# A change to a kernel

A Trainium2 kernel in raw Bass. Each change is traced through the code before it is run; then its result is given, and at the end why.

## The inputs

From the reference program:

~~~python
D_MODEL = 1024
BATCH = 1
SEQ = 256
DEPTH = 4
N_MIXERS = 3
ROPE_THETA = 500000.0
EPS = 1e-6
Q_BLOCK = 128
MASK_VALUE = -1e30
A_HEADS = 8
A_HEAD_DIM = D_MODEL // A_HEADS // 2
A_V_DIM = 2 * A_HEAD_DIM
A_ROT = A_HEAD_DIM // 4
B_HEADS = 16
B_Q_RANK = 384
B_KV_RANK = 256
B_NOPE = 64
B_ROPE = 32
B_V = 64
C_GROUPS = ((128, 1), (512, 4), (2048, 16))
C_HEADS = 16
C_HEAD_DIM = 64
C_ROT = C_HEAD_DIM // 4
C_BLOCK = 64
FFN_DIM = -(-8 * D_MODEL // (3 * 256)) * 256
N_A = (DEPTH + 2) // 3
N_B = (DEPTH + 1) // 3
N_C = DEPTH // 3
DEPTH_2 = 2
POOL_GROUPS = 4
POOL_GROUP_DIM = 64
POOL_WINDOWS = (2, 4, 8, 16)
D_POOL = POOL_GROUPS * POOL_GROUP_DIM
D_CONV = 256
CONV_WIDTH = 31
N_HEADS = 8
N_KV_HEADS = 2
HEAD_DIM = 64
D_ATTN = N_HEADS * HEAD_DIM
D_KV = N_KV_HEADS * HEAD_DIM
IDX_HEADS = 8
IDX_DIM = 64
TOPK_MAX = 256
ROPE_THETA_2 = 10000.0
N_BRANCH = 3
D_IN = sum(IN_SIZES)
D_FF = 2816
FFN_CONV_WIDTH = 3
LN_EPS = 1e-5
DEEPNORM_ALPHA = (2 * DEPTH_2) ** 0.25
def setup_inputs(seed=0):
    out = dict(first_inputs(seed))
    for name, value in second_inputs(seed + 1).items():
        if name != "x":
            out[name + "_2"] = value
    return out
def setup_inputs(seed=0):
    import zlib
    import numpy as np
    out = dict(_drawn_inputs(seed))
    spreads = {}
    factors = {'final_norm': 2.731,
     'a_subln': 2.762,
     'b_q_norm': 8.0,
     'b_kv_norm': 7.553,
     'b_in_2': 5.649,
     'conv_dw_b_2': 8.0,
     'conv_ln_g_2': 8.0,
     'conv_ln_b_2': 21.382,
     'ffn_dw_b_2': 6.285,
     'pool_scale_2': 4.004}
    for name, (base, spread) in spreads.items():
        noise = np.random.default_rng([zlib.crc32(name.encode()), seed]).standard_normal(out[name].shape)
        drawn = base * np.exp(spread * noise) if base else spread * noise
        out[name] = jnp.asarray(drawn.astype(out[name].dtype))
    for name, factor in factors.items():
        out[name] = (out[name] * factor).astype(out[name].dtype)
    return out
~~~

## The kernel

This version passes the check below. Parts that the changes do not touch are left out, as marked.

~~~python
import math
from contextlib import ExitStack
import numpy as np
import concourse.bass as bass
from concourse import mybir
F32 = mybir.dt.float32
F32R = mybir.dt.float32r
I32 = mybir.dt.int32
ALU = mybir.AluOpType
ACT = mybir.ActivationFunctionType
AX = mybir.AxisListType
P = 128
T = 256
NT = T // P
D = 1024
KT = D // P
# ... lines 17 to 24 left out
HD = 64
# ... lines 26 to 37 left out
SWAP_16 = [*range(16, 32), *range(16)]
# ... lines 39 to 58 left out
B_FIRST, B_WO = 6, 20
# ... lines 60 to 111 left out
        self.index, self.loads, self.slot = index, loads, index % SLOTS
# ... lines 113 to 117 left out
def build(nc, t, stages=99):
    with ExitStack() as ctx:
# ... lines 120 to 127 left out
        hT = sb("hT", [P, KT, T])
# ... lines 129 to 131 left out
        sq = sb("sq", [P, KT, T])
        pres = sb("pres", [P, 6 * T])
        rots = sb("rots", [P, 4 * T])
        tab = sb("tab", [P, 6, T])
# ... lines 136 to 142 left out
        rs = sb("rs", [P, 16])
# ... lines 144 to 158 left out
        with ExitStack() as area:
            Q = sb("Q", [P, 6144], where=area)
            K = sb("K", [P, 6144], where=area)
            V = sb("V", [P, 6144], where=area)
# ... lines 163 to 200 left out
        pre = [pres[:, 2 * T * i:2 * T * (i + 1)] for i in range(3)]
# ... lines 202 to 216 left out
        rawB = V[:, 4608:4608 + 3 * T].rearrange("p (m n) -> p m n", n=T)
        latB = hT[:, 0:2, :]
        tabB = hT[:, 4:6, :]
        kr = hT[:, 6, :]
# ... lines 221 to 271 left out
        rs_ready = sem("rs_ready")
# ... lines 273 to 280 left out
        gains_landed = {"sq": sem("gains_landed_sq"), "Z": sem("gains_landed_z")}
# ... lines 282 to 287 left out
        kr_ready = sem("kr_ready")
# ... lines 289 to 292 left out
        lat_squares = sem("lat_squares")
        lat_vars = sem("lat_vars")
        lat_std = sem("lat_std")
        lat_ready = sem("lat_ready")
# ... lines 297 to 300 left out
        dve_step = sem("dve_step")
# ... lines 302 to 405 left out
        def _(pe):
# ... lines 407 to 417 left out
            def close(ins, *what):
                n_done[0] += 1
                ins.then_inc(pe_done, 1)
                for w in what:
                    w.done = n_done[0]
# ... lines 423 to 437 left out
            def parts(u, width):
                return view(width)(w_hi[u.slot]), view(width)(w_lo[u.slot])
# ... lines 440 to 444 left out
            def tiles(outs, w, cols, src, k=KT, gate=None, halved=False):
                for j in range(k):
                    if halved and j == k // 2:
                        pe.wait_ge(lo_ready, 1)
                    if gate is not None:
                        pe.wait_ge(h_ready, gate + j + 1)
                    s = [x[:, j, :] for x in src]
                    for m, (o, c) in enumerate(zip(outs, cols)):
                        mm = product(o, [x[:, j, c:c + P] for x in w], s, j == 0 and m == 0, j == k - 1)
                return mm
            def halves(bank):
                return [banks[bank][:, 0:T], banks[bank][:, T:2 * T]]
# ... lines 457 to 507 left out
            def norm_sums():
# ... lines 509 to 513 left out
            def norm_spread():
# ... lines 515 to 610 left out
            def first_by_tokens(u, gate, at):
                w, held = parts(u, 256), []
                for tt in range(NT):
# ... lines 614 to 616 left out
                    for n, k in enumerate(SPLIT_TILES):
                        if n % 2 == 0:
                            pe.wait_ge(h_ready, gate + (KT * tt + n) // 2 + 1)
# ... lines 620 to 668 left out
            def wo(name, l, tag, bank0, src_items=None, src=h, between=None):
                base = None if src_items else count(h_ready, 4) - 4
                def ready(n, i):
# ... lines 672 to 681 left out
            def ffn(name_up, name_down, l, tag, in_tokens=None):
                gate = count(h_ready, KT) - KT
# ... lines 684 to 728 left out
                def ready(n, i):
# ... lines 730 to 736 left out
            def attn_a(i):
                l = i // 3
                gate = count(h_ready, KT) - KT
# ... lines 740 to 772 left out
                def turn_back(pair):
                    pe.wait_ge(head_scaled, count(head_scaled))
                    if pair and A_OUT_BANK[pair - 1] == A_OUT_BANK[pair]:
                        pe.wait_ge(h_ready, gate + KT + pair)
# ... lines 777 to 781 left out
                def between(t):
# ... lines 783 to 790 left out
                    if t == A_WO:
                        pe.wait_ge(h_ready, gate + KT + 2)
                for n, (kind, pair) in enumerate(A_UNITS):
                    u = next_unit(block_loads("a_w_qkv", l, 1024 * "qkv".index(kind) + 256 * pair))
                    w = parts(u, 256)
                    x = open_item(n % 2)
                    x.pre = n % 3
                    if n == 0:
                        close(tiles(halves(x.bank), w, (0, P), h, gate=gate, halved=i == 0), x, u)
                    for half in range(2):
                        if kind == "v":
                            mm = token_major(halves(x.bank)[half], w, slice(0, 256), half)
                        elif n:
                            mm = tiles([halves(x.bank)[half]], w, (half * P,), h)
                        if half and n:
                            close(mm, x, u)
                        if (n, half) == (1, 1):
                            norm_sums()
                        if (n, half) == (2, 0):
                            norm_spread()
# ... lines 811 to 818 left out
            def attn_b(i):
                gate = count(h_ready, KT) - KT
                rot0 = count(rot_ready, 8) - 8
                us, raw_items, xs = [], [], []
# ... lines 823 to 859 left out
                def between(t):
                    if t == B_STATS:
                        pe.wait_ge(lat_squares, count(lat_squares, 3))
                        stat.append(open_item(4, released=False))
                        stats(4, 0, sq, range(3))
                        close(stats(4, 2, sq, range(3, 5)), stat[0])
# ... lines 866 to 869 left out
                        close(spread(7, T, 2, rs_heads), stat[1])
                    if t in B_SCORES_AT:
                        scores(B_SCORES_AT[t])
                    for hd, bank in B_TURN_AT.get(t, ()):
                        turn(hd, bank)
                    if t in B_VALUES_AT:
                        values(B_VALUES_AT[t])
                wa = rows_of("b_w_a", 0)
                for n in range(3):
                    if n < 2:
                        u = next_unit(block_loads("b_w_a", 0, 256 * n))
                    else:
# ... lines 882 to 890 stand in the diff
                wq = rows_of("b_w_qb", 0)
                lat = (lat_hi, lat_lo)
                slot = B_FIRST
                lat0 = count(lat_ready, 5) - 5
                def next_item():
                    x = open_item(len(xs) % 3)
                    xs.append(x)
                    return x
                for kind, n in B_UNITS:
                    if kind == "q":
                        u = next_unit([(lambda s, z=z: s[:, 0:1152].rearrange("p (k n) -> p k n", n=384)[:, :, 192 * z:192 * z + 192],
                                        wq[:, :, n * 384 + 192 * z:n * 384 + 192 * z + 192]) for z in range(2)])
                        w = [x[:, 0:1152].rearrange("p (k n) -> p k n", n=384) for x in (w_hi[u.slot], w_lo[u.slot])]
                        pe.wait_ge(lat_ready, lat0 + 3)
                        for m in range(2):
                            x = next_item()
                            x.pre = 2 * n + m
# ... lines 908 to 914 left out
                            between(slot)
                            slot += 1
                    else:
                        u = next_unit(deep_loads("b_w_kvb", 0, 0, n * 1024))
                        w = parts(u, 1024)
                        pe.wait_ge(lat_ready, lat0 + 5)
                        for m in range(4):
                            x = next_item()
                            for hh in range(2):
                                col = (2 * m + hh) * P
                                for j in range(2):
                                    mm = product(halves(x.bank)[hh], [y[:, j, col:col + P] for y in w],
# ... lines 927 to 929 left out
                            if m % 2:
                                between(slot)
                                slot += 1
# ... lines 933 to 943 left out
                        between(slot)
                        slot += 1
                    us.append(u)
                for name, what in (("units", us), ("raw", raw_items), ("q", q_items), ("k", k_items), ("v", v_items), ("S", S),
# ... lines 948 to 955 left out
            def attn_c(i):
                gate = count(h_ready, KT) - KT
                rot0 = count(rot_ready, 8 * C_GROUPS) - 8 * C_GROUPS
                us, xs, vs = [], [], {}
                S, TT, O = {}, {}, []
# ... lines 961 to 1038 left out
            def mix(l):
                gate = count(h_ready, KT) - KT
# ... lines 1041 to 1234 left out
        def _(sp):
            sp.dma_start(xrows, t["x"][0].rearrange("(t p) n -> p t n", p=P)).then_inc(x_landed, 16)
            def load(u, loads):
                for dst, src in loads:
                    sp.dma_start(dst(raw[u.slot]), src).then_inc(landed[u.slot], 16)
# ... lines 1240 to 1247 left out
            while n < len(units):
                u = units[n]
                if n == SLOTS:
# ... lines 1251 to 1255 left out
                    for (a, b, col) in ((0, P, Z_V), (P, P + 8, Z_WI)):
                        sp.dma_start(brow[0:1, :, a:b], t["b_in_2"][:, col:col + b - a].unsqueeze(0)).then_inc(consts_landed, 16)
# ... lines 1258 to 1291 left out
        def _(pool):
# ... lines 1293 to 1301 left out
            def split_hidden():
                def step(j, at, n, i=None):
                    k = tiles_before + n + 1
                    pool.wait_ge(product_ready, k if i is None else i * 3 + k)
                    gp.tensor_copy(hid_hi[:, at], hT[:, j, :]).then_inc(hid_step, 1)
# ... lines 1307 to 1316 left out
            def add_squares():
                pool.wait_ge(squares_ready, added[0])
                pool.wait_ge(h_ready, added[1])
                gp.tensor_tensor(sq[:, 0:4, :], sq[:, 0:4, :], sq[:, 4:8, :], ALU.add).then_inc(squares_added, 1)
                pool.wait_ge(squares_added, added[2] + 1)
                gp.tensor_tensor(sq[:, 0:2, :], sq[:, 0:2, :], sq[:, 2:4, :], ALU.add).then_inc(squares_added, 1)
                added[2] += 2
            for kind, arg in phases():
# ... lines 1325 to 1333 left out
                if kind == "B":
                    seen_b += 1
                    pool.wait_ge(kr_ready, seen_b)
                    gp.tensor_copy(kT[64:96, 0:B_HEADS, :],
                                   kr[64:96, :].unsqueeze(1).to_broadcast([32, B_HEADS, T])).then_inc(kr_spread, 1)
# ... lines 1339 to 1373 left out
        def _(act):
            tally = {}
            fn = nc.scalar.activation
# ... lines 1377 to 1381 left out
            def freed(x):
                act.wait_ge(bank_free[x.bank], x.free)
            def free(ins, x):
                ins.then_inc(bank_free[x.bank], 1)
            def round_unit(slot, nth, i=None, step=0):
                act.wait_ge(landed[slot], 32 * nth if i is None else i * (32 * step) + 32 * nth)
                nc.scalar.copy(w_hi[slot][:], raw[slot][:]).then_inc(hi_ready, 1)
# ... lines 1389 to 1396 left out
            def refill(u, i=None):
                if i is None and u.index + SLOTS >= total[0]:
                    return
                done(u, i)
                round_unit(u.slot, u.index // SLOTS + 2, i, u.span // SLOTS)
# ... lines 1402 to 1426 left out
            def second():
                act.wait_ge(angles_ready, 2)
                fn(tabd[:, 1, :], red, ACT.Sin)
                fn(tabd[:, 0, :], scr, ACT.Sin, scale=-1.0, bias=eps[:, 2:3]).then_inc(sines_ready, 1)
            def rms(source, at, ordered):
                freed(items["start"][1])
                for j, x in enumerate(source):
                    freed(x)
                    for k in (2 * j, 2 * j + 1):
                        fn(ordered(h_hi[:, k, :], False), ordered(xT[:, k, :], True), ACT.Identity,
# ... lines 1437 to 1441 left out
                for j in range(4):
                    s = slice(2 * j, 2 * j + 2)
                    fn(ordered(sq[:, s, :], False), ordered(xT[:, s, :], True), ACT.Square).then_inc(squares_ready, 1)
                if late:
                    refill(late.pop())
                else:
                    round_unit(2, 1)
            def norm_deviation():
                deviation(items[norm[0]][0], ((0, 2, D),))
            def whole_deviation(x, n, e, out):
                done(x)
                free(fn(out, banks[x.bank][:, 0:T], ACT.Sqrt, scale=1.0 / n, bias=eps[:, e:e + 1]), x)
            def deviation(s, spans, e=0):
                done(s)
                for a, b, n in spans:
                    ins = fn(std[:, a:b], banks[s.bank][:, a:b], ACT.Sqrt, scale=1.0 / n, bias=eps[:, e:e + 1])
                free(ins, s)
            norm = [None]
            def pair_of(x):
                return banks[x.bank][:].rearrange("p (m n) -> p m n", m=2)
            def attn_a(i):
# ... lines 1463 to 1467 left out
                def evict(n):
# ... lines 1469 to 1471 left out
                    if kind == "v":
                        for tt in range(NT):
                            ins = fn(vA[:, tt, 256 * pair:256 * pair + 256], pair_of(x)[:, tt, :], ACT.Identity,
                                     scale=rs[:, tt:tt + 1], bias=eps[:, 3:4])
                        free(ins, x)
                    else:
                        before = [r for r, m in enumerate(rotations) if m < n and xs[m].pre == x.pre]
                        if before:
                            act.wait_ge(rot_ready, rotated + before[-1] + 1)
                        free(fn(pre[x.pre][:], banks[x.bank][:], ACT.Copy, scale=HD ** -0.5 if kind == "q" else 1.0), x)
                for t_ in range(A_WO + 8):
                    n, half = t_ // 2, t_ % 2
                    if t_ == 3:
                        norm_deviation()
# ... lines 1486 to 1495 left out
                    if t_ in A_SCORES_AT:
                        hd = A_SCORES_AT[t_]
                        for z, s in enumerate(S[hd]):
                            act.wait_ge(negmax_ready, count(negmax_ready))
                            for tt in range(NT):
                                k = 2 * z + tt
                                ins = fn(expoA[hd % 4][:, k * T:(k + 1) * T], banks[s.bank][:, tt * T:(tt + 1) * T], ACT.Exp,
# ... lines 1503 to 1505 left out
                    if t_ in A_SUMS_AT:
# ... lines 1507 to 1510 left out
                        fn(sq[:, 4:6, :], pair_of(O[g]), ACT.Square).then_inc(head_squares, 1)
                    if t_ in A_NORM_AT:
# ... lines 1513 to 1515 left out
                        fn(std_heads[:, c], std_heads[:, c], ACT.Sqrt, scale=1.0 / P, bias=eps[:, 0:1]).then_inc(head_std, 1)
                    if t_ in A_OUT_AT:
# ... lines 1518 to 1520 left out
                        fn(o_hi[:, 2 * g:2 * g + 2, :], pair_of(b), ACT.Identity, scale=subg[:, l:l + 1],
# ... lines 1522 to 1524 left out
                    elif half and n < len(A_UNITS) + 3:
                        refill(wo_units[n - len(A_UNITS)])
                late.append(wo_units[3])
            def attn_b(i):
                us, raw_items, q, k, v, S, TT, O, stat = (items[i, name] for name in ("units", "raw", "q", "k", "v", "S", "T", "O",
                                                                                     "stat"))
                wo_units = items[(i, "wo"), "units"][0]
                gain = ROW["b_q_norm"]
                rotated = count(rot_ready, 8) - 8
                def high_part(n, m):
                    j = gain + 2 * n + m
                    fn(lat_hi[:, 2 * n + m, :], pair_of(raw_items[n])[:, m, :], ACT.Identity, scale=pcol[:, j:j + 1],
# ... lines 1537 to 1546 stand in the diff
                high_part(1, 0)
                refill(us[1])
                done(raw_items[2])
                fn(sq[:, 4, :], pair_of(raw_items[2])[:, 0, :], ACT.Square).then_inc(lat_squares, 1)
                free(nc.scalar.copy(rawB[:, 1:3, :], pair_of(raw_items[2])), raw_items[2])
                refill(us[2])
                act.wait_ge(lat_vars, 1)
                fn(std_heads[:, 0:4], std_heads[:, 0:4], ACT.Sqrt, bias=eps[:, 0:1]).then_inc(lat_std, 1)
                count(rs_ready, 2)
                slot = B_FIRST
                def softmax(t_):
                    for hd, bank in B_TURN_AT.get(t_, ()):
                        if hd >= 4:
                            act.wait_ge(pe_done, TT[hd - 4].used)
                        done(TT[hd])
                        free(nc.scalar.copy(expoBT[hd % 4], banks[bank][:]), TT[hd])
                    if t_ in B_SCORES_AT:
                        pair = B_SCORES_AT[t_]
                        for e, s in enumerate(S[pair]):
                            hd = 2 * pair + e
                            act.wait_ge(negmax_ready, count(negmax_ready))
                            for tt in range(NT):
                                ins = fn(expoB[hd % 8][:, tt * T:(tt + 1) * T], banks[s.bank][:, tt * T:(tt + 1) * T], ACT.Exp,
                                         bias=negmax[hd % 4][:, tt:tt + 1], accum_out=esum[hd % 4][:, tt:tt + 1])
                            free(ins, s)
                    if t_ in B_VALUES_AT and B_VALUES_AT[t_] % 2:
                        g = B_VALUES_AT[t_] // 2
                        done(O[g])
                        nc.scalar.copy(h_hi[:, 2 * g:2 * g + 2, :], pair_of(O[g])).then_inc(hi_part, 1)
# ... lines 1576 to 1579 left out
                for n, (kind, m) in enumerate(B_UNITS):
                    if kind == "q":
                        for z in (2 * m, 2 * m + 1):
                            x = q[z]
                            done(x)
                            if z == 2:
                                act.wait_ge(kr_ready, 1)
                            if z >= 3:
                                act.wait_ge(rot_ready, rotated + z - 2)
                            free(fn(pre[z % 3][0:96, :], banks[x.bank][0:96, :], ACT.Copy,
# ... lines 1590 to 1594 left out
                            softmax(slot)
                            slot += 1
                            if z % 2:
                                refill(us[3 + n])
                    else:
                        for z in range(4 * m, 4 * m + 4):
                            evict_k(z)
                            if z % 2:
                                softmax(slot)
                                slot += 1
# ... lines 1605 to 1609 left out
                        softmax(slot)
                        slot += 1
                for t_ in range(B_WO, B_WO + 8):
                    softmax(t_)
# ... lines 1614 to 1616 left out
            def attn_c(i):
                us, xs = items[i, "units"], items[i, "x"]
                S, TT, O = items[i, "S"], items[i, "T"], items[i, "O"]
# ... lines 1620 to 1623 left out
                def evict(n):
# ... lines 1625 to 1627 left out
                    if kind == "v":
                        for tt in range(NT):
                            ins = fn(vC[:, quad % 2, tt, g, :], pair_of(x)[:, tt, :], ACT.Identity,
                                     scale=rs[:, tt:tt + 1], bias=eps[:, 3:4])
                        free(ins, x)
                    else:
                        before = [r for r, m in enumerate(rotations) if m < n and xs[m].pre == x.pre]
                        if before:
                            act.wait_ge(rot_ready, rotated + before[-1] + 1)
                        free(fn(pre[x.pre][:], banks[x.bank][:], ACT.Copy, scale=-HD ** -0.5 if kind == "q" else 1.0), x)
                for n in range(len(C_UNITS) + 4):
                    for half in range(2):
                        t_ = 2 * n + half
                        if t_ == 4:
                            norm_deviation()
# ... lines 1643 to 1653 left out
                        if t_ - 1 in C_SCORES_AT:
                            pair, tt = C_SCORES_AT[t_ - 1]
                            for e in range(2):
                                hd = 2 * pair + e
                                freed(S[pair, tt][e])
                                p = expoC[hd % 4][:, 512 * tt:512 * (tt + 1)]
                                fn(p, p, ACT.Exp, scale=-1.0, bias=negmax[hd % 4][:, tt:tt + 1],
                                   accum_out=esum[hd % 4][:, tt:tt + 1]).then_inc(exp_ready, 1)
                        if t_ in C_VALUES_AT and C_VALUES_AT[t_] % 2:
# ... lines 1663 to 1665 left out
                            nc.scalar.copy(out, pair_of(O[g]).rearrange("p m (c u) -> p m c u", c=4)).then_inc(hi_part, 1)
# ... lines 1667 to 1674 left out
            def ffn(tag, before):
                head, body, tail = items[tag, "up"]
                def step(j, n, u, x, i=None):
# ... lines 1678 to 1680 left out
                    fn(pre[j][:, 0:T], pre[j][:, 0:T], ACT.Silu).then_inc(gate_ready, 1)
# ... lines 1682 to 1694 left out
            def ln(tag, source, last):
# ... lines 1696 to 1715 left out
                def round_rows(tt):
                    for at, j in enumerate(SPLIT_TILES[::2]):
# ... lines 1718 to 1721 left out
                        else:
                            act.wait_ge(h_ready, items["gate", k] + 4 * tt + at - 1)
# ... lines 1724 to 1748 left out
            def mix(l):
# ... lines 1750 to 1758 left out
                def evict(kind):
# ... lines 1760 to 1771 left out
                    elif kind in M_TURNED:
# ... lines 1773 to 1775 left out
                        offset(lambda m: pre[x.pre][:, m * T:(m + 1) * T], x, (B_KI, B_QI, B_QI + 2, B_K, B_Q, B_Q + 2)[k],
                               tiles=2 if k else 1, scale=-HD ** -0.5 if kind in ("q0", "q1") else 1.0)
# ... lines 1778 to 1781 left out
                for t_ in range(2 * len(M_UNITS)):
# ... lines 1783 to 1792 left out
                    if M_CLN_AT.get(t_) == 1:
                        act.wait_ge(centred, count(centred))
                        fn(sq[:, 0:2, :], conv_y[:], ACT.Square).then_inc(squares_ready, 1)
# ... lines 1796 to 1805 left out
                    if M_VALUES_AT.get(t_, 0) % 2:
                        g = M_VALUES_AT[t_] // 2
                        done(O[g])
                        nc.scalar.copy(attn_hi[:, 2 * g:2 * g + 2, :], pair_of(O[g])).then_inc(hi_part, 1)
# ... lines 1810 to 1825 left out
                    if t_ == 43:
                        fn(gates[:, 8:16, :], gates[:, 8:16, :], ACT.Sigmoid).then_inc(gates_ready, 1)
                    if t_ == 44:
                        fn(gates[:, 16:22, :], gates[:, 16:22, :], ACT.Sigmoid).then_inc(gates_ready, 1)
                def round_part(m):
                    act.wait_ge(to_split, count(to_split))
                    nc.scalar.copy(h_hi[:, 2 * m:2 * m + 2, :], hT[:, 2 * m:2 * m + 2, :]).then_inc(hi_part, 1)
# ... lines 1833 to 1839 left out
            def ffn2(tag, l, before):
                head, body, tail = items[tag, "up"]
                w, b = ROW["ffn_dw_w_2"] + l * FCW * 44 + 2 * 44, ROW["ffn_dw_b_2"] + l * 44
                def step(n, j, u, x, i=None):
# ... lines 1844 to 1854 left out
                    fn(pre[j][:, 0:T], pre[j][:, 0:T], ACT.Silu).then_inc(gate_ready, 1)
# ... lines 1856 to 1865 left out
            for kind, arg in phases():
                if kind == "lambda":
                    act.wait_ge(lam_sums, 1)
                    fn(lame[:], lams[:], ACT.Exp).then_inc(lam_exps, 1)
# ... lines 1870 to 1888 left out
        def _(dve):
# ... lines 1890 to 1898 left out
            def freed(x, i=None):
                dve.wait_ge(bank_free[x.bank], x.free if i is None else i * x.step_free + x.free)
            def free(ins, x):
                ins.then_inc(bank_free[x.bank], 1)
            def link(ins, behind=0):
                steps[0] += 1
                ins.then_inc(dve_step, 1)
                if steps[0] > behind:
                    dve.wait_ge(dve_step, steps[0] - behind)
            def rest(slot, nth, i=None, step=0):
                dve.wait_ge(hi_ready, nth if i is None else i * step + nth)
                v_.tensor_tensor(w_lo[slot][:], raw[slot][:], w_hi[slot][:].bitcast(F32), ALU.subtract).then_inc(lo_ready, 1)
# ... lines 1911 to 1918 left out
            def add_squares():
                n = count(squares_added, 2) - 1
                dve.wait_ge(squares_ready, count(squares_ready, 4))
                v_.tensor_tensor(sq[:, 0:4, :], sq[:, 0:4, :], sq[:, 4:8, :], ALU.add).then_inc(squares_added, 1)
                dve.wait_ge(squares_added, n)
                v_.tensor_tensor(sq[:, 0:2, :], sq[:, 0:2, :], sq[:, 2:4, :], ALU.add).then_inc(squares_added, 1)
            def refill(u, i=None):
                if i is None and u.index + SLOTS >= total[0]:
                    return
                rest(u.slot, u.index + SLOTS + 1, i, u.span)
# ... lines 1929 to 1966 left out
            def lambdas():
                dve.wait_ge(lam_landed, 16 * 8)
                for n in range(2):
                    ins = v_.tensor_tensor(lamp[:, 2 * n:2 * n + 2, :], lamv[:, 4 * n:4 * n + 2, :],
# ... lines 1971 to 2050 left out
            def spread_out(dst, table=None):
                b = items[norm[0]][1]
                done(b)
                r = banks[b.bank][:, 0:T]
                if table is None:
                    free(v_.tensor_copy(dst, r), b)
                else:
                    free(v_.tensor_tensor(dst, table, r.unsqueeze(1).to_broadcast([P, 2, T]), ALU.mult), b)
                freed(b)
# ... lines 2060 to 2070 left out
            def rotate(n, x, r, dst, cos, sin, i=None, lo=0, hi=P, tiles=2, ready=rot_ready):
# ... lines 2072 to 2082 left out
                v_.tensor_tensor(dst, dst, r3, ALU.add).then_inc(ready, 1)
            def swap_rotate(x, dst, cos, sin, swap, lo=0, hi=P, tiles=2, ready=rot_ready):
                w = tiles * T
                freed(x)
                shape = [hi - lo, tiles, T]
                def wide(tb):
                    return tb[lo:hi, :].unsqueeze(1).to_broadcast(shape)
                swaps[0] += 1
                p, r = pre[x.pre][lo:hi, 0:w], rot[swaps[0] % 2][lo:hi, 0:w]
                p3, r3 = (a.rearrange("p (m n) -> p m n", m=tiles) for a in (p, r))
                v_.stream_shuffle(r, p, swap).then_inc(swapped, 1)
                v_.tensor_tensor(dst, p3, wide(cos), ALU.mult)
                dve.wait_ge(swapped, 2 * swaps[0] - 1)
                v_.tensor_tensor(r3, r3, wide(sin), ALU.mult).then_inc(swapped, 1)
                dve.wait_ge(swapped, 2 * swaps[0])
                v_.tensor_tensor(dst, dst, r3, ALU.add).then_inc(ready, 1)
            swaps = [0]
            def attn_a(i):
# ... lines 2101 to 2108 left out
                def difference(hd):
                    e = expoA[hd % 4]
                    rec = [erec[(2 * hd + z) % 4] for z in range(2)]
                    for z in range(2):
                        freed(S[hd][z])
                        link(v_.reciprocal(rec[z][:], esum[(2 * hd + z) % 4][:]))
                    link(v_.tensor_scalar(rec[1][:], rec[1][:], neglam[:, l:l + 1], None, ALU.mult))
# ... lines 2116 to 2118 left out
                    link(ins)
                    for tt in range(NT):
                        e0, e1 = e[:, tt * T:(tt + 1) * T], e[:, 512 + tt * T:512 + (tt + 1) * T]
                        ins = v_.scalar_tensor_tensor(e0, e1, rec[1][:, tt:tt + 1], e0, ALU.mult, ALU.add)
                    ins.then_inc(probs_ready, 1)
                def sums(g):
                    dve.wait_ge(head_squares, count(head_squares))
                    v_.tensor_reduce(std_heads[:, 4 * g:4 * g + 4], sq[:, 4:6, :].rearrange("p m (t n) -> p (m t) n", t=NT), AX.X,
                                     ALU.add).then_inc(head_sums, 1)
                def scale_out(g):
                    o = O[g]
                    b = banks[o.bank][:].rearrange("p (m n) -> p m n", n=P)
                    v_.tensor_tensor(scaled.rearrange("p (m n) -> p m n", n=P), b,
                                     rs_heads[:, 4 * g:4 * g + 4].unsqueeze(2).to_broadcast([P, 4, P]),
                                     ALU.mult).then_inc(head_scaled, 1)
                def split(g):
                    b = items[i, "out"][g]
                    dve.wait_ge(hi_part, count(hi_part))
                    hi, lo = o_hi[:, 2 * g:2 * g + 2, :], oA_lo[:, 2 * g:2 * g + 2, :]
                    v_.scalar_tensor_tensor(lo, banks[b.bank][:].rearrange("p (m n) -> p m n", m=2), subg[:, l:l + 1],
                                            hi.bitcast(F32), ALU.mult, ALU.subtract).then_inc(h_ready, 1)
                for t_ in range(A_WO + 8):
# ... lines 2141 to 2145 left out
                    if half == 0 and n:
                        if n == 2:
                            deviations()
                            spread_out(hT[:, 0:2, :], tab[:, 0:2, :])
                        for r in (0, 1) if n == 2 else (n - 1,):
                            if n > 1 and r < len(A_UNITS) and A_UNITS[r][0] != "v":
                                kind, pair = A_UNITS[r]
                                m = 2 * pair + (KT if kind == "k" else 0)
                                swap_rotate(xs[r], qT[:, m:m + 2, :], hT[:, 0, :], hT[:, 1, :], SWAP_8)
                    if t_ in A_SUMS_AT:
                        sums(A_SUMS_AT[t_])
                    if t_ in A_NORM_AT:
# ... lines 2158 to 2160 left out
                        link(v_.reciprocal(rs_heads[:, c], std_heads[:, c]))
# ... lines 2162 to 2170 left out
            def attn_b(i):
                us, raw_items, q, S, O, stat = (items[i, name] for name in ("units", "raw", "q", "S", "O", "stat"))
                wo_units = items[(i, "wo"), "units"][0]
                gain = ROW["b_q_norm"]
                def low_part(n, m, x):
                    j = 2 * n + m
                    if m == 0:
                        dve.wait_ge(hi_part, count(hi_part, 2 - n))
                    ins = v_.scalar_tensor_tensor(lat_lo[:, j, :], banks[x.bank][:, m * T:(m + 1) * T], pcol[:, gain + j:gain + j + 1],
                                                  lat_hi[:, j, :].bitcast(F32), ALU.mult, ALU.subtract)
                    ins.then_inc(lat_ready, 1)
# ... lines 2182 to 2186 left out
                def normalise(pair):
                    for e, s in enumerate(S[pair]):
                        hd = 2 * pair + e
                        freed(s)
                        link(v_.reciprocal(erec[hd % 4][:], esum[hd % 4][:]))
                        for tt in range(NT):
                            p = expoB[hd % 8][:, tt * T:(tt + 1) * T]
                            ins = v_.tensor_scalar(p, p, erec[hd % 4][:, tt:tt + 1], None, ALU.mult)
                        ins.then_inc(probs_ready, 1)
                def split(g):
                    dve.wait_ge(hi_part, count(hi_part))
                    free(v_.tensor_tensor(h_lo[:, 2 * g:2 * g + 2, :], banks[5][:].rearrange("p (m n) -> p m n", m=2),
# ... lines 2199 to 2210 stand in the diff
                v_.scalar_tensor_tensor(std_heads[:, 2:4], banks[s.bank][:, 2:4], 1.0 / B_KVR, rs_heads[:, 4:6], ALU.mult,
                                        ALU.mult).then_inc(lat_vars, 1)
                dve.wait_ge(lat_std, 1)
# ... lines 2214 to 2219 stand in the diff
                                            banks[b.bank][:, T:2 * T], ALU.mult, ALU.mult).then_inc(to_split, 1)
                free(v_.tensor_tensor(tabB, tab[:, 2:4, :], banks[b.bank][:, 0:T].unsqueeze(1).to_broadcast([P, 2, T]), ALU.mult), b)
                for j in (3, 4):
# ... lines 2223 to 2236 stand in the diff
                    if t_ in B_SCALE_AT:
# ... lines 2238 to 2258 stand in the diff
                source[:] = items[i, "wo"], None
            def attn_c(i):
                us, xs = items[i, "units"], items[i, "x"]
                S, TT, O = items[i, "S"], items[i, "T"], items[i, "O"]
                wo_units = items[(i, "wo"), "units"][0]
                def mask_scores(pair, tt):
                    for e, s in enumerate(S[pair, tt]):
                        hd = 2 * pair + e
                        if tt == 0 and hd >= 4:
                            for it in TT[hd - 4]:
                                done(it)
                        done(s)
# ... lines 2271 to 2273 left out
                def scale(hd):
                    link(v_.reciprocal(erec[hd % 4][:], esum[hd % 4][:]))
# ... lines 2276 to 2279 left out
                for n in range(len(C_UNITS) + 4):
                    for half in range(2):
                        t_ = 2 * n + half
                        if half == 0 and n:
# ... lines 2284 to 2286 left out
                            if n == 3:
                                spread_out(hT[:, 0:2, :], tab[:, 4:6, :])
                            for r in (0, 1, 2) if n == 3 else (n - 1,):
                                if n > 2 and r < len(C_UNITS) and C_UNITS[r][1] != "v":
                                    quad, kind, g = C_UNITS[r]
                                    dst = (qC if kind == "q" else kC)[:, quad % 2, g, :, :]
                                    swap_rotate(xs[r], dst, hT[:, 0, :], hT[:, 1, :], SWAP_8)
                        if t_ in C_SCORES_AT:
                            if t_ == min(C_SCORES_AT):
                                dve.wait_ge(cmask_landed, 16)
                                link(v_.tensor_scalar(cmask, cmask, -1.0, None, ALU.mult))
# ... lines 2298 to 2303 left out
                        if t_ in C_VALUES_AT and C_VALUES_AT[t_] % 2:
                            g = C_VALUES_AT[t_] // 2
                            dve.wait_ge(hi_part, count(hi_part))
                            hi, lo = (x[:, 2 * g:2 * g + 2, :].rearrange("p m (u c) -> p m c u", c=4) for x in (o_hi, o_lo))
                            src = banks[O[g].bank][:].rearrange("p (m c u) -> p m c u", m=2, c=4)
                            free(v_.tensor_tensor(lo, src, hi.bitcast(F32), ALU.subtract), O[g])
                late.append(wo_units[3])
                source[:] = items[i, "wo"], None
            def ffn(tag, before):
                head, body, tail = items[tag, "up"]
                g0 = count(gate_ready, FT) - FT
                def step(j, n, u, x, i=None):
                    done(x, i)
                    free(v_.tensor_tensor(pre[j].rearrange("p (m n) -> p m n", m=2),
                                          banks[x.bank][:].rearrange("p (m n) -> p m n", m=2),
                                          hT[:, 4, :].unsqueeze(1).to_broadcast([P, 2, T]), ALU.mult), x)
# ... lines 2320 to 2325 left out
                    v_.tensor_tensor(hT[:, j, :], pre[j][:, T:2 * T], pre[j][:, 0:T], ALU.mult).then_inc(product_ready, 1)
                refill(head[0][0])
                deviations()
                spread_out(hT[:, 4, :])
# ... lines 2330 to 2339 left out
            def ln(tag, last):
# ... lines 2341 to 2343 left out
                if folded:
                    where = "sq"
                    dve.wait_ge(gains_landed["sq"], 48)
# ... lines 2347 to 2349 left out
                else:
                    where = "sq"
                    dve.wait_ge(gains_landed["sq"], 48 + 16 * n)
                def scale_rows(tt):
# ... lines 2354 to 2358 left out
                    else:
                        xs = add_tokens(2 * tt), add_tokens(2 * tt + 1)
                        freed(xs[1])
# ... lines 2362 to 2406 left out
            def mix(l):
# ... lines 2408 to 2451 left out
                def convolve():
                    dve.wait_ge(glu_ready, l + 1)
                    cw, cb = ROW["conv_dw_w_2"] + l * CONV_W * 2, ROW["conv_dw_b_2"] + 2 * l
                    for j in range(CONV_W):
                        for m in range(2):
# ... lines 2457 to 2460 left out
                            else:
                                ins = v_.scalar_tensor_tensor(y, hh, wj, y, ALU.mult, ALU.add)
# ... lines 2463 to 2520 left out
                def merge(kind, m):
# ... lines 2522 to 2529 left out
                    if kind != "pool_out":
                        freed(x)
                        ins = v_.tensor_tensor(dst, dst, tmp, ALU.add)
# ... lines 2533 to 2536 left out
                def split(m):
                    dve.wait_ge(hi_part, count(hi_part))
                    s = slice(2 * m, 2 * m + 2)
                    v_.tensor_tensor(h_lo[:, s, :], hT[:, s, :], h_hi[:, s, :].bitcast(F32), ALU.subtract).then_inc(h_ready, 1)
# ... lines 2541 to 2599 left out
            def ffn2(tag, l, before):
# ... lines 2601 to 2605 left out
                def step(n, j, u, x, i=None):
# ... lines 2607 to 2617 left out
                    for m, tile in ((0, 0), (1, 22)):
# ... lines 2619 to 2621 left out
                        ins = v_.scalar_tensor_tensor(o[:, 2:], b[:, :T - 2], col(w + tile + n), o[:, 2:], ALU.mult, ALU.add)
                    free(ins, x)
                    refill(u, i)
                def make(j, n, i):
# ... lines 2626 to 2629 left out
                    v_.tensor_tensor(hT[:, j, :], pre[j][:, 0:T], pre[j][:, T:2 * T], ALU.mult).then_inc(product_ready, 1)
# ... lines 2631 to 2674 left out
def constants():
# ... lines 2676 to 2699 left out
    tab = np.stack([ca, sa, cb, sb_, ca[:, order], sa[:, order]], 1)
# ... lines 2701 to 2732 left out
~~~

## The check

Each version is built for the chip and then run in the instruction-level simulator with its race detector on. The run must end, and the outputs must be finite and agree with the reference within bounds. A version can fail by a data race, a semaphore race, a deadlock, NaN or inf, wrong values, a read of memory that it has not written, or a refusal by the build. The simulator fills memory that was never written with NaN and refuses most reads of bytes that still belong to an earlier tile.

## Change 1, to the kernel above

~~~diff
--- before.py
+++ after.py
@@ -882,9 +882,12 @@
                         u = next_unit([(lambda s: view(256)(s)[:, :, 0:P], wa[:, :, 512:640]),
                                        (lambda s: view(256)(s)[:, :, 192:224], wa[:, :, 640:672])])
                     raw_items.append(open_item(n, released=n == 2))
-                    close(tiles(halves(n), parts(u, 256), (0, P), h, gate=gate if n == 0 else None), raw_items[n], u)
-                    if n < 2:
-                        (norm_sums, norm_spread)[n]()
+                    if n == 0:
+                        close(tiles(halves(n), parts(u, 256), (0, P), h, gate=gate), raw_items[n], u)
+                    else:
+                        tiles([halves(n)[0]], parts(u, 256), (0,), h)
+                        (norm_sums, norm_spread)[n - 1]()
+                        close(tiles([halves(n)[1]], parts(u, 256), (P,), h), raw_items[n], u)
                     us.append(u)
                 probs0 = count(probs_ready, B_HEADS) - B_HEADS
                 q_items, k_items, v_items = [], [], []
@@ -1537,10 +1540,11 @@
                        bias=eps[:, 3:4]).then_inc(hi_part, 1)
                 done(raw_items[0])
                 high_part(0, 0)
-                norm_deviation()
-                fn(sq[:, 0:2, :], pair_of(raw_items[0]), ACT.Square).then_inc(lat_squares, 1)
                 high_part(0, 1)
                 refill(us[0])
+                norm_deviation()
+                act.wait_ge(lat_ready, 2)
+                fn(sq[:, 0:2, :], pair_of(raw_items[0]), ACT.Square).then_inc(lat_squares, 1)
                 done(raw_items[1])
                 fn(sq[:, 2:4, :], pair_of(raw_items[1]), ACT.Square).then_inc(lat_squares, 1)
                 nc.scalar.copy(rawB[:, 0, :], pair_of(raw_items[1])[:, 1, :])
@@ -2199,12 +2203,17 @@
                                           h_hi[:, 2 * g:2 * g + 2, :].bitcast(F32), ALU.subtract), O[g])
                 for m in range(2):
                     low_part(0, m, raw_items[0])
+                refill(us[0])
                 deviations()
-                refill(us[0])
-                spread_out(hT[:, 7, :])
                 link(v_.tensor_tensor(rs_heads[:, 4:6], rs[:, 0:2], rs[:, 0:2], ALU.mult))
                 low_part(1, 0, raw_items[1])
                 refill(us[1])
+                spread_out(hT[:, 7, :])
+                freed(raw_items[2])
+                raw_items[2].pre = 2
+                link(v_.tensor_tensor(pre[2][64:96, 0:T], rawB[64:96, 2, :], hT[64:96, 7, :], ALU.mult))
+                swap_rotate(raw_items[2], kr[64:96, :].unsqueeze(1), tab[:, 2, :], tab[:, 3, :], SWAP_16, lo=64, hi=96, tiles=1,
+                            ready=kr_ready)
                 s, b = stat
                 done(s)
                 v_.scalar_tensor_tensor(std_heads[:, 0:2], banks[s.bank][:, 0:2], 1.0 / B_QR, rs_heads[:, 4:6], ALU.mult, ALU.mult)
@@ -2214,6 +2223,7 @@
                 link(v_.reciprocal(rs_heads[:, 0:4], std_heads[:, 0:4]))
                 v_.tensor_tensor(rs_heads[:, 0:4].rearrange("p (z n) -> p z n", z=2), rs_heads[:, 0:4].rearrange("p (z n) -> p z n", z=2),
                                  rs[:, 0:2].unsqueeze(1).to_broadcast([P, 2, 2]), ALU.mult).then_inc(rs_ready, 1)
+                refill(us[2])
                 done(b)
                 for j in (0, 1):
                     v_.scalar_tensor_tensor(latB[:, j, :], rawB[:, j, :], pcol[:, gain + 3 + j:gain + 4 + j],
@@ -2223,14 +2233,9 @@
                     dve.wait_ge(hi_part, count(hi_part))
                     v_.tensor_tensor(lat_lo[:, j, :], latB[:, j - 3, :], lat_hi[:, j, :].bitcast(F32),
                                      ALU.subtract).then_inc(lat_ready, 1)
-                freed(raw_items[2])
-                raw_items[2].pre = 2
-                link(v_.tensor_tensor(pre[2][64:96, 0:T], rawB[64:96, 2, :], hT[64:96, 7, :], ALU.mult))
-                swap_rotate(raw_items[2], kr[64:96, :].unsqueeze(1), tab[:, 2, :], tab[:, 3, :], SWAP_16, lo=64, hi=96, tiles=1,
-                            ready=kr_ready)
                 freed(b)
-                refill(us[2])
                 slot = B_FIRST
+                waiting = []
                 def softmax(t_):
                     if t_ in B_SCORES_AT:
                         maxima(B_SCORES_AT[t_])
@@ -2238,21 +2243,24 @@
                         normalise(B_SCALE_AT[t_])
                     if t_ in B_VALUES_AT and B_VALUES_AT[t_] % 2:
                         split(B_VALUES_AT[t_] // 2)
+                def softmax_and_refill(t_):
+                    softmax(t_)
+                    if waiting:
+                        refill(waiting.pop())
                 for n, (kind, m) in enumerate(B_UNITS):
                     if kind == "q":
                         for z in (2 * m, 2 * m + 1):
-                            softmax(slot)
+                            softmax_and_refill(slot)
                             slot += 1
                             q[z].pre = z % 3
                             swap_rotate(q[z], qT[0:96, 2 * z:2 * z + 2, :], tabB[:, 0, :], tabB[:, 1, :], SWAP_16, hi=96)
-                        refill(us[3 + n])
                     else:
                         for z in range(3):
-                            softmax(slot)
+                            softmax_and_refill(slot)
                             slot += 1
-                        refill(us[3 + n])
+                    waiting.append(us[3 + n])
                 for t_ in range(B_WO, B_WO + 8):
-                    softmax(t_)
+                    softmax_and_refill(t_)
                     if t_ % 2 and t_ < B_WO + 6:
                         refill(wo_units[(t_ - B_WO) // 2])
                 late.append(wo_units[3])
~~~

### Trace

1. The hunks in order.
 - PE, `attn_b`: raw units 1 and 2 are computed one half bank at a time, with `norm_sums()` and `norm_spread()` between the halves. This touches banks 1 and 2 and `pe_done`.
 - ACT: `high_part(0, 1)` and `refill(us[0])` move ahead of `norm_deviation()`. `act.wait_ge(lat_ready, 2)` is added before the Square of bank 0 into `sq[:, 0:2]`.
 - DVE, first part: `refill(us[0])` moves ahead of `deviations()`. `spread_out(hT[:, 7, :])` moves behind `rs_heads[:, 4:6] = rs*rs`, `low_part(1, 0)` and `refill(us[1])`. The kr rotation follows it.
 - DVE, middle: `refill(us[2])` moves ahead of `done(b)`, and the old kr block is removed.
 - DVE, loop: unit refills go through the `waiting` list and run after the next softmax slot.

2. Does splitting a bank into two `tiles` calls spoil the accumulation? `product(..., j == 0 and m == 0, j == k - 1)` now starts a group twice per bank. The second start clears the written bits of the whole 2 KiB bank, but not its data, as the Trainium skill's PSUM page states. Half 0 has finished all 8 values of j, so nothing adds to it again. Half 1 overwrites columns T:2T and then accumulates. `attn_a` has the same shape in `tiles([halves(x.bank)[half]], w, (half * P,), h)`. The column starts 0 and P equal the earlier pair `(0, P)`.

3. Can the new PE order form a cycle?
 - PE finishes unit 0, half of unit 1, `norm_sums`, closes unit 1, then half of unit 2, `norm_spread`, and closes unit 2.
 - ACT needs raw 0, rounds `us[0]`'s slot, then needs the sums, which PE issues without raw 1 being closed.
 - DVE runs two low parts and `refill(us[0])`, whose `hi_ready` comes from the ACT refill placed ahead of `norm_deviation`. It then runs `deviations()`.
 - ACT's `lat_ready >= 2` is met by `low_part(0, 0)` and `low_part(0, 1)`, which need only `hi_part` 2, and both of those increments are already issued. There is one B layer (N_B = 5 // 3 = 1), so the literal 2 is right.
 - Raw 1 and raw 2 then close, provided `norm_spread` gets its `rs` from `deviations()`. No cycle is visible.

4. Is bank 0 or 1 overwritten by the q items too early? Raw 0 and raw 1 are opened with `released=False`, so the guard is `pe.wait_ge(lat_ready, lat0 + 3)`. The third increment is `low_part(1, 0)`, which waits for the third `hi_part` from `high_part(1, 0)`. On ACT that follows both Squares and the `rawB[:, 0, :]` copy. ACT is strict FIFO, so both banks have been read by then. DVE and ACT reads of bank 0 are kept apart by `act.wait_ge(lat_ready, 2)`, and reads of bank 1 by the `hi_part` wait.

5. Does a Square overwrite `sq` while `norm_sums` still reads it? All three Squares follow `norm_deviation()`, whose `done(s)` waits for the sums' matmuls. The order holds.

6. The moved read of `rs`. The old order on DVE was:
 - `deviations()`
 - `refill(us[0])`
 - `spread_out(hT[:, 7, :])`
 - `link(v_.tensor_tensor(rs_heads[:, 4:6], rs[:, 0:2], rs[:, 0:2], ALU.mult))`

 `spread_out` starts with `done(b)`, the result of PE's `norm_spread`, which has to consume the fresh `rs`, and it ends with `freed(b)`. So the square of `rs` started well after `rs` was complete. The new order is `deviations()` and then at once the `rs*rs` instruction.

7. What closes that read now? `link` increments and waits after its own instruction, so it does not cover the producer of `rs` in front of it. `refill(us[0])`, with its `hi_ready` wait and a large `tensor_tensor`, now lies before `deviations()`, so it does not separate them either. The skill's VectorE page says that the pipeline drain does not make a same-engine read-after-write safe, and that small [P, n] results can be read stale without a semaphore. The kernel itself follows that rule: `link(v_.reciprocal(...))` before each use of `erec`, and a `swapped` wait in `swap_rotate`. The only possible closer is a wait or an explicit drain at the end of `deviations()`, whose body is left out.

8. What do the printed lines suggest about that body? ACT accounts `count(rs_ready, 2)` for this layer: one is the visible `.then_inc(rs_ready, 1)` on `rs_heads`, so the other probably belongs to `deviations()`. The visible one carries no DVE self-wait. The callers in `attn_a` and `ffn` follow `deviations()` directly with `spread_out`, whose `done(b)` gives the order for free. A self-wait would have been unneeded in those callers. This makes an unordered write and read of `rs[:, 0:2]` likely, though not proved.

9. The kr rotation moved up. `rawB[64:96, 2, :]` is written by ACT's `free(nc.scalar.copy(rawB[:, 1:3, :], ...), raw_items[2])`, and `freed(raw_items[2])` waits for it. That copy precedes ACT's `lat_vars` wait, so there is no cycle. `hT[64:96, 7, :]` is complete through `spread_out`'s closing `freed(b)`. Both SBUF inputs start at partition 64, one quadrant. `pre[2]` is protected afterwards by ACT's `kr_ready` wait at `z == 2`. Pool's copy into `kT` just starts earlier. The lines naming older users of those bytes are left out, but the norm for this layer already implies that the previous phase's matmuls were consumed.

10. The `waiting` list. The first unit appends `us[3]`. The next unit's first softmax pops it and the remaining calls find the list empty. A middle q unit makes two calls and a kv unit three, so it never holds more than one entry. The last unit's entry is popped at `t_ = B_WO`, before `refill(wo_units[0])` at `B_WO + 1`. Refill order is unchanged, so the `hi_ready` and `lo_ready` numbering stays. The delayed refill feeds a unit SLOTS places later, while that softmax concerns the very next unit. SLOTS itself is not printed, but `round_unit(2, 1)` shows at least three slots. No deadlock follows.

11. Weighing. Semaphore totals, PSUM reuse, the split groups and the delayed refills hold on the printed lines. The one order removed and not visibly replaced is the one between the write of `rs` in `deviations()` and the DVE read in `rs*rs`. The forecast is that the race detector reports this read-after-write. The doubt is a possible self-wait inside the hidden `deviations()`, in which case the version passes.

Verdict before the run: it fails with a data race (chance of passing: 43 in 100).

### Result

The version failed with a data race.

~~~text
RaceCondition: Single-core race (core 0)
READ(rs) without proper synchronization with prior op WRITE(rs) which is DVE instruction #283, but this READ is only synchronized with DVE instructions through #278.
Prior Instruction I-18155 : DVE Reciprocal wait:S[bank_free7]>=13 out=[dt.float32@rs_set:[[16, 128], [1, 2]]] in=[dt.float32@std_set:[[16, 128], [1, 2]]]  update:S[rs_ready]++1
Current Instruction I-18156 : DVE TensorTensor out=[dt.float32@rs_heads_set+4:[[16, 128], [1, 2]]] in=[dt.float32@rs_set:[[16, 128], [1, 2]], dt.float32@rs_set:[[16, 128], [1, 2]]] op=AluOpType.mult  update:S[dve_step]++1
~~~

## Trying a fix

Steps 6 and 7 found it: `rs*rs` (I-18156) reads `rs` behind the Reciprocal, DVE #283, while ordered only through #278. The repair must supply a wait that covers #283; `spread_out`'s `done(b)` did so before, so the square goes back behind that call.

~~~diff
--- before.py
+++ after.py
@@ -2206,8 +2206,8 @@
                 refill(us[0])
                 deviations()
-                link(v_.tensor_tensor(rs_heads[:, 4:6], rs[:, 0:2], rs[:, 0:2], ALU.mult))
                 low_part(1, 0, raw_items[1])
                 refill(us[1])
                 spread_out(hT[:, 7, :])
+                link(v_.tensor_tensor(rs_heads[:, 4:6], rs[:, 0:2], rs[:, 0:2], ALU.mult))
                 freed(raw_items[2])
                 raw_items[2].pre = 2
~~~

`done(b)` waits for the PE work of `norm_spread`, which consumes the fresh `rs`, so #283 is complete before the square, as in the passing kernel. `rs_heads[:, 4:6]` is first read after `done(s)`, and `link` still closes its write. The number of increments of each semaphore is unchanged. The remaining risk is a race hidden behind this one, in the early kr rotation or the split raw units, whose helpers are partly left out. Chance of passing: 84 in 100.

The patched version passed the check.

The pass confirms that an order from the write of `rs` to the square was what the version lacked; the patched version was not run on a chip. The patch cures the fault and gives up only the square's early place: it again follows the `norm_spread` result. That this result consumes `rs` is inferred, since the body of `norm_spread` is left out. A Vector wait on `rs_ready` ahead of the square would be another place to mend; its count is not printed.

## Why change 1 failed

The rule is on the Trainium skill's VectorE page: the drain between two Vector instructions does not make a same-engine read-after-write safe. The stale reads measured there were a [P, 1] scalar operand and the tail of a just-written tile. A two-column result read by the very next instruction fits that hazard, so a chip would likely be harmed too (not run). Before the change, `done(b)` in `spread_out(hT[:, 7, :])` protected the read.

The trace in hindsight. The forecast was right, by the right cause. Steps 6 and 7 decided it, and both hold, except that step 7 gives the page's stale reads as "small [P, n] results", which is wider than the [P, 1] operand measured there. Steps 7 and 8 left open whether `deviations()` ends in a self-wait. The message shows that no wait covered the Reciprocal's write before the read, and its `S[rs_ready]++1` agrees with the count in step 8. The patched version keeps the split bank groups, the `lat_ready` wait of 2, the earlier kr rotation and the `waiting` list, and the check accepts them together; no run tested one of them alone.

To carry over. When a Vector read is moved ahead of a block that waits, check whether that block's wait on another engine was the only thing ordering the read behind a same-engine write; a wait attached after the reader does not replace it.
